# A change to a kernel

A Trainium2 kernel in Tile. Each change is traced through the code before it is run; then its result is given, and at the end why.

## The inputs

From the reference program:

~~~python
D_MODEL = 1024
BATCH = 1
SEQ = 512
DEPTH = 2
N_MIXERS = 2
S5_GROUP = 16
S5_GROUPS = D_MODEL // S5_GROUP
S5_STATE = 64
N_HEADS = 16
HEAD_DIM = D_MODEL // N_HEADS
IDX_HEADS = 8
IDX_DIM = 64
TOPK_MAX = 256
Q_BLOCK = 128
ROPE_THETA = 10000.0
D_FF = ((8 * D_MODEL // 3 + 255) // 256) * 256
N_S5 = (DEPTH + 1) // 2
N_DSA = DEPTH // 2
DSA_PROJ = 3 * D_MODEL + IDX_HEADS * IDX_DIM + IDX_DIM + IDX_HEADS
EPS = 1e-6
kernel_name = 'hybrid_s5_dsa_swiglu_trunk'
_drawn_inputs = setup_inputs
def setup_inputs(seed: int = 0) -> dict:
    key = jax.random.key(seed)
    ks = jax.random.split(key, 20)
    f32 = jnp.float32
    nrm = lambda k, shape, s: jax.random.normal(k, shape, f32) * s
    x = jax.random.normal(ks[0], (BATCH, SEQ, D_MODEL), f32)
    n_idx = jnp.arange(S5_STATE, dtype=f32)
    s5_lambda_re = -0.5 + nrm(ks[1], (N_S5, S5_GROUPS, S5_STATE), 0.01)
    s5_lambda_im = math.pi * n_idx[None, None, :] + nrm(ks[2], (N_S5, S5_GROUPS, S5_STATE), 0.01)
    s5_log_dt = jax.random.uniform(ks[3], (N_S5, S5_GROUPS), f32, math.log(1e-3), math.log(1e-1))
    s5_b_re = nrm(ks[4], (N_S5, S5_GROUPS, S5_STATE, S5_GROUP), (2 * S5_GROUP) ** -0.5)
    s5_b_im = nrm(ks[5], (N_S5, S5_GROUPS, S5_STATE, S5_GROUP), (2 * S5_GROUP) ** -0.5)
    s5_c_re = nrm(ks[6], (N_S5, S5_GROUPS, S5_GROUP, S5_STATE), (2 * S5_STATE) ** -0.5)
    s5_c_im = nrm(ks[7], (N_S5, S5_GROUPS, S5_GROUP, S5_STATE), (2 * S5_STATE) ** -0.5)
    s5_d = nrm(ks[8], (N_S5, D_MODEL), 1.0)
    s5_w_glu = nrm(ks[9], (N_S5, D_MODEL, 2 * D_MODEL), D_MODEL ** -0.5)
    dsa_w_in = nrm(ks[10], (N_DSA, D_MODEL, DSA_PROJ), D_MODEL ** -0.5)
    dsa_q_norm = 1.0 + nrm(ks[11], (N_DSA, HEAD_DIM), 0.02)
    dsa_k_norm = 1.0 + nrm(ks[12], (N_DSA, HEAD_DIM), 0.02)
    dsa_w_o = nrm(ks[13], (N_DSA, D_MODEL, D_MODEL), D_MODEL ** -0.5)
    ffn_w_gate_up = nrm(ks[14], (DEPTH, D_MODEL, 2 * D_FF), D_MODEL ** -0.5)
    ffn_w_down = nrm(ks[15], (DEPTH, D_FF, D_MODEL), D_FF ** -0.5)
    norm_mix = 1.0 + nrm(ks[16], (DEPTH, D_MODEL), 0.02)
    norm_ffn = 1.0 + nrm(ks[17], (DEPTH, D_MODEL), 0.02)
    return {'x': x, 's5_lambda_re': s5_lambda_re, 's5_lambda_im': s5_lambda_im, 's5_log_dt': s5_log_dt,
            's5_b_re': s5_b_re, 's5_b_im': s5_b_im, 's5_c_re': s5_c_re, 's5_c_im': s5_c_im,
            's5_d': s5_d, 's5_w_glu': s5_w_glu, 'dsa_w_in': dsa_w_in, 'dsa_q_norm': dsa_q_norm,
            'dsa_k_norm': dsa_k_norm, 'dsa_w_o': dsa_w_o, 'ffn_w_gate_up': ffn_w_gate_up,
            'ffn_w_down': ffn_w_down, 'norm_mix': norm_mix, 'norm_ffn': norm_ffn}
def setup_inputs(seed=0):
    import zlib
    import numpy as np
    out = dict(_drawn_inputs(seed))
    spreads = {}
    factors = {'s5_lambda_re': 8.0, 'dsa_q_norm': 8.0, 'dsa_k_norm': 8.0, 'norm_mix': 2.902}
    for name, (base, spread) in spreads.items():
        noise = np.random.default_rng([zlib.crc32(name.encode()), seed]).standard_normal(out[name].shape)
        drawn = base * np.exp(spread * noise) if base else spread * noise
        out[name] = jnp.asarray(drawn.astype(out[name].dtype))
    for name, factor in factors.items():
        out[name] = (out[name] * factor).astype(out[name].dtype)
    return out
~~~

## The kernel

This version passes the check below. Parts that the changes do not touch are left out, as marked.

~~~python
from contextlib import ExitStack
from functools import partial
import numpy as np
import concourse.bass as bass
import concourse.tile as tile
from concourse import mybir
from concourse.masks import make_identity
from concourse._compat import with_exitstack
F32 = mybir.dt.float32
F32R = mybir.dt.float32r
BF16 = mybir.dt.bfloat16
I32 = mybir.dt.int32
AF = mybir.ActivationFunctionType
ALU = mybir.AluOpType
AX = mybir.AxisListType
PSUM = bass.MemoryType.PSUM
P = 128
D = 1024
S = 512
KT = D // P
FF = 2816
FT = FF // P
EPS = 1e-6
TB = S // P
G = 64
H16 = 16
SP = 64
GP = G // 2
T8 = 8
NCH = S // T8
UN = 8
UGP = GP // UN
GLU_BLOCKS = (0, 5, 3, 2, 2, 2, 1, 1)
PIECES = ((0, 0, 0), (0, 3, 2), (0, 4, 2), (0, 4, 2), (1, 4, 3), (2, 4, 4), (1, 3, 2), (1, 3, 3))
VADD = (1, 2, 3, 4, 5, 6, 7)
WADD = ()
WSUB = ()
GLO = True
MACT = True
ROUND = 12582912.0
LOG2E = 1.4426950408889634
LN2_HI = 0.693359375
LN2_LO = -2.12194440e-4
EXPC = (1.9875691500e-4, 1.3981999507e-3, 8.3334519073e-3, 4.1665795894e-2, 1.6666665459e-1, 5.0000001201e-1)
TWO_PI = 0.6366197723675814
PIO2 = (1.5703125, 4.837512969970703125e-4, 7.549789948768648e-8)
SINC = (-1.9515295891e-4, 8.3321608736e-3, -1.6666654611e-1)
COSC = (2.443315711809948e-5, -1.388731625493765e-3, 4.166664568298827e-2)
NH = 16
HD = 64
IH = 8
TOPK = 128
FILL = -1.0e30
GONE = -3.0e38
NEG = 2.0**100
AHEAD = 2
NA = 15
NB = 4
def rope_consts():
    inv = (10000.0 ** (-np.arange(0, HD, 2) / HD)).astype(np.float32)
    ang = np.arange(S, dtype=np.float32)[:, None] * inv[None, :]
    cos = np.cos(ang).astype(np.float32)
    sin = np.sin(ang).astype(np.float32)
    return np.concatenate([cos, cos, -sin, sin], axis=1)
def braid(*steps):
    out, live = [None] * len(steps), list(enumerate(steps))
    while live:
        for it in list(live):
            try:
                next(it[1])
            except StopIteration as e:
                out[it[0]] = e.value
                live.remove(it)
    return out
class Small:
    def __init__(self, eng, pool, shape, tag):
        self.eng, self.pool, self.shape, self.tag, self.n = eng, pool, list(shape), tag, 0
    def new(self, dt=F32):
        self.n += 1
        return self.pool.tile(self.shape, dt, name=f"{self.tag}{self.n}")
    def tt(self, a, b, op, out=None):
        out = self.new() if out is None else out
        self.eng.tensor_tensor(out, a, b, op=op)
        return out
    def mul(self, a, b, out=None):
        return self.tt(a, b, ALU.mult, out)
    def add(self, a, b, out=None):
        return self.tt(a, b, ALU.add, out)
    def sub(self, a, b, out=None):
        return self.tt(a, b, ALU.subtract, out)
    def ts(self, a, s1, s2, op0, op1=None, out=None):
        out = self.new() if out is None else out
        if op1 is None:
            self.eng.tensor_scalar(out, a, s1, None, op0=op0)
        else:
            self.eng.tensor_scalar(out, a, s1, s2, op0=op0, op1=op1)
        return out
    def stt(self, a, s, b, op0, op1, out=None):
        out = self.new() if out is None else out
        self.eng.scalar_tensor_tensor(out, a, s, b, op0=op0, op1=op1)
        return out
    def exp_steps(self, x):
        x = self.ts(x, -87.0, 88.0, ALU.max, ALU.min)
        yield
        n = self.ts(x, LOG2E, ROUND, ALU.mult, ALU.add)
# ... lines 106 to 120 left out
    def exp(self, x):
        return braid(self.exp_steps(x))[0]
    def cos_sin_steps(self, th, out):
        ks, sq = (self.pool.tile([P, 2] + self.shape[1:], F32, name=n) for n in ("ks", "sq"))
# ... lines 125 to 172 left out
        a, b = (self.pool.tile([P, 2] + self.shape[1:], F32, name=f"cs{i}") for i in range(2))
# ... lines 174 to 178 left out
class Trunk:
    def __init__(self, tc, ctx):
        self.tc, self.nc = tc, tc.nc
        nc = tc.nc
        self.cp = ctx.enter_context(tc.tile_pool(name="const", bufs=1))
        self.xp = ctx.enter_context(tc.tile_pool(name="xp", bufs=1))
        self.hp = ctx.enter_context(tc.tile_pool(name="hp", bufs=1))
        self.wp = ctx.enter_context(tc.tile_pool(name="wp", bufs=3))
        self.ap = ctx.enter_context(tc.tile_pool(name="ap", bufs=1))
        self.tp = ctx.enter_context(tc.tile_pool(name="tp", bufs=2))
        self.pp = ctx.enter_context(tc.tile_pool(name="pp", bufs=4, space=PSUM))
        self.ident = self.cp.tile([P, P], F32, name="ident")
        make_identity(nc, self.ident)
        self.ones = self.cp.tile([P, P], F32, name="ones")
        nc.vector.memset(self.ones, 1.0)
        self.mean = self.cp.tile([P, 1], F32, name="mean")
        nc.vector.memset(self.mean, 1.0 / D)
        self.mhalf = self.cp.tile([P, 8], F32, name="mhalf")
# ... lines 197 to 199 left out
    def slot(self, tag, shape, name, dt=F32):
        return self.ap.tile(shape, dt, name=name, tag=tag)
    def scratch(self, k, shape, name, dt=F32):
        return self.xp.tile(shape, dt, name=name, tag=f"x{k}")
    def hslot(self, k, shape, name, dt=F32):
        return self.hp.tile(shape, dt, name=name, tag=f"h{k}")
    def tmp(self, tag, name=None):
        bufs = dict(A=2, B=2, ssq=1)[tag]
        return self.tp.tile([P, S], F32, name=name or tag, tag=tag, bufs=bufs)
    def acc(self, which=None):
        if which is None:
            self.turn = 1 - self.turn
            which = self.turn
        return self.pp.tile([P, S], F32, name=f"acc{which}", bufs=2)
    def tr(self):
        return self.pp.tile([P, S], F32, name="tr", bufs=2)
    def lg(self):
        return self.pp.tile([P, S], F32, name="lg", bufs=2)
    def wblock(self, src, nk, cols, lo_engine=None):
        nc = self.nc
        raw_t = self.wp.tile([P, KT * P], F32, name="w_raw", bufs=2)
        hi_t = self.wp.tile([P, KT * P], F32R, name="w_hi", bufs=3)
        lo_t = self.wp.tile([P, KT * P], F32R, name="w_lo", bufs=3)
        raw, hi, lo = (t[:, : nk * cols] for t in (raw_t, hi_t, lo_t))
        v = "p (k c) -> p k c"
        nc.sync.dma_start(out=raw.rearrange(v, k=nk), in_=src)
        nc.scalar.activation(hi, raw, AF.Copy)
        if lo_engine is None:
            nc.vector.tensor_tensor(lo, raw, hi, op=ALU.subtract)
        else:
            lo_engine.tensor_tensor(lo, raw, hi, op=ALU.subtract)
        return hi.rearrange(v, k=nk), lo.rearrange(v, k=nk)
    def mm3(self, out, whi, wlo, xx, start, stop):
        mm = self.nc.tensor.matmul
        mm(out, lhsT=whi, rhs=xx[:, 0], start=start, stop=False)
        mm(out, lhsT=whi, rhs=xx[:, 1], start=False, stop=False)
        mm(out, lhsT=wlo, rhs=xx[:, 0], start=False, stop=stop)
    def norm_split(self, gain):
        nc = self.nc
        h = []
        ssq = self.tmp("ssq")
        for k in range(KT):
            hk = self.hslot(k, [P, 2, S], f"h{k}", F32R)
            nc.scalar.activation(hk[:, 0], self.x[k], AF.Copy, scale=gain[:, k : k + 1])
            nc.vector.scalar_tensor_tensor(
                hk[:, 1], self.x[k], gain[:, k : k + 1], hk[:, 0], op0=ALU.mult, op1=ALU.subtract)
            if k == 0:
                nc.scalar.activation(ssq, self.x[k], AF.Square)
            else:
                sq = self.tmp("A", "sq")
                nc.scalar.activation(sq, self.x[k], AF.Square)
                nc.vector.tensor_tensor(ssq, ssq, sq, op=ALU.add)
            h.append(hk)
        pr = self.tr()
        for t in range(TB):
            nc.tensor.matmul(pr[:, t : t + 1], lhsT=ssq[:, t * P : (t + 1) * P], rhs=self.mean, start=True, stop=True)
        ms = self.cp.tile([P, TB], F32, name="ms")
        nc.vector.tensor_scalar(ms, pr[:, :TB], EPS, None, op0=ALU.add)
        rt = self.cp.tile([P, TB], F32, name="rt")
        nc.gpsimd.tensor_tensor(rt, ms, self.mhalf[:, :TB], op=ALU.pow)
        return h, rt
    def rinv_bcast(self, rt):
        nc = self.nc
        diag = self.tmp("A", "diag")
        for t in range(TB):
            nc.vector.tensor_scalar(diag[:, t * P : (t + 1) * P], self.ident, rt[:, t : t + 1], None, op0=ALU.mult)
        pb = self.tr()
        nc.tensor.matmul(pb, lhsT=self.ones, rhs=diag, start=True, stop=True)
        rinv = self.tmp("ssq", "rinv")
        nc.vector.tensor_copy(rinv, pb)
        return rinv
    def ffn(self, gain, w_gu, w_dn, after=None):
# ... lines 272 to 277 left out
        for f in range(NA):
            a.append(("a", f))
        for f in range(NA, FT):
            a.append(("b", (f - NA) // 2, (f - NA) % 2))
        at, big = [], {}
        for f in range(FT):
            ps = []
            for off in (0, FF):
                whi, wlo = self.wblock(gu[:, :, off + f * P : off + (f + 1) * P], KT, P)
                pt = self.acc()
                for k in range(KT):
                    self.mm3(pt, whi[:, k], wlo[:, k], h[k], k == 0, k == KT - 1)
                ps.append(pt)
            g = self.tmp("A", "g")
            nc.vector.tensor_tensor(g, ps[0], rinv, op=ALU.mult)
# ... lines 293 to 296 left out
            if a[f][0] == "a":
                t = self.slot(f"a{f}", [P, 2, S], f"f{f}", F32R)
            else:
                _, i, j = a[f]
                if i not in big:
# ... lines 302 to 304 left out
            nc.vector.tensor_tensor(t[:, 1], u, t[:, 0], op=ALU.subtract)
            at.append(t)
        for d in range(KT):
            pt = self.acc()
            f0 = 0
            for n in (8, 7, 7):
                whi, wlo = self.wblock(dn[:, f0 : f0 + n, d * P : (d + 1) * P], n, P)
                for j in range(n):
                    f = f0 + j
                    self.mm3(pt, whi[:, j], wlo[:, j], at[f], f == 0, f == FT - 1)
                f0 += n
            if after is not None and d > 0:
                after(d - 1)
            nc.vector.tensor_tensor(self.x[d], pt, self.x[d], op=ALU.add)
        if after is not None:
            after(KT - 1)
    def s5(self, gain_row, x_ap, lre, lim, ldt, b_re, b_im, c_re, c_im, d_ap, w_glu):
        nc, tc = self.nc, self.tc
        V, PL, AC, PE = nc.vector, nc.gpsimd, nc.scalar, nc.tensor
        ident = self.ident
        wg = w_glu.rearrange("(k p) f -> p k f", p=P)
        st = ExitStack()
        sp = st.enter_context(tc.tile_pool(name="s5s", bufs=1, side="right"))
        manual = ExitStack()
        E_ = mybir.EngineType
        manual.enter_context(tc.manual_schedule(engines={E_.PE, E_.DVE, E_.Activation, E_.Pool}))
        U = [self.hslot(i, [P, 16, NCH], f"U{i}") for i in range(4)]
        def Ug(g):
            return U[g // 16][:, g % 16]
# ... lines 334 to 339 left out
        Csw = sp.tile([P, G, H16], F32, name="Csw")
        Dd = self.hslot(7, [P, D], "Dd")
        pwt = sp.tile([P, 2, T8, GP], F32, name="pwt")
        qt = sp.tile([P, 2, T8, GP], F32, name="qt")
        qr, qi = qt[:, 0], qt[:, 1]
        qs = sp.tile([P, T8, GP], F32, name="qs")
        ephr = sp.tile([P, 6, GP], F32, name="ephr")
        ephi = sp.tile([P, 6, 2, GP], F32, name="ephi")
        r8 = sp.tile([P, GP], F32, name="r8")
# ... lines 349 to 351 left out
        ldt2 = sp.tile([GP, 2], F32, name="ldt2")
# ... lines 353 to 356 left out
        def load_x(j):
            for e in range(2):
                nc.sync.dma_start(out=xc[j][e * NCH : (e + 1) * NCH], in_=xv[e, :, j])
# ... lines 360 to 370 left out
        DR = P - 32
        nc.sync.dma_start(out=Dd[DR:], in_=d_ap.rearrange("(o d) -> o d", o=1).to_broadcast([32, D]))
        sgn = sp.tile([P, 1], F32, name="sgn")
        V.memset(sgn[:SP], 1.0)
        V.memset(sgn[SP:], -1.0)
        warm = sp.tile([P, 1], F32, name="warm")
        AC.activation(warm, self.mean, AF.Gelu_apprx_tanh)
        NG = UGP * 2 * H16
        CZ = [sp.tile([P, 2, UGP, 2, H16], F32, name=f"Cz{i}") for i in range(2)]
        MM = [self.slot(f"a{10 + i}", [P, T8, NG], f"M{i}") for i in range(2)]
        RT = self.scratch(7, [P, 2, UGP, NCH], "RT")
# ... lines 382 to 386 left out
        ldb = sp.tile([GP, 2, SP], F32, name="ldb")
        V.tensor_copy(ldb, ldt2.unsqueeze(2).to_broadcast([GP, 2, SP]))
        pp = self.lg()
# ... lines 390 to 392 left out
        prm = sp.tile([P, 3, GP], F32, name="prm")
        V.tensor_copy(prm.rearrange("p a b -> p (a b)"), pp[:, : 3 * GP])
        ss = sp.tile([P, T8 // 2], F32, name="ss")
        def square_tokens(j):
            junk = self.slot("a14", [P, D], "junk")
            AC.activation(junk, xc[j], AF.Square, accum_out=ss[:, j : j + 1])
        bi = self.scratch(2, [P, GP, H16], "bi")
        for i, t in ((0, Br), (1, bi)):
            pb = self.tr()
            for h in range(H16):
                PE.transpose(pb[:, h * GP : (h + 1) * GP], bst[i][:, :, h], ident[:GP, :GP])
            square_tokens(i)
            AC.activation(t, pb.rearrange("p (h g) -> p g h", h=H16), AF.Copy)
            for g2 in range(2):
                hs = slice(g2 * SP, (g2 + 1) * SP)
                PL.tensor_tensor(t[hs], t[hs], gb[hs, :, g2], op=ALU.mult)
        square_tokens(2)
        square_tokens(3)
# ... lines 411 to 413 left out
        ln = sp.tile(st2, F32, name="ln")
# ... lines 415 to 418 left out
        cs = sp.tile(st2, F32, name="cs")
        er = braid(sm.exp_steps(sm.mul(lr, dt)), sm.cos_sin_steps(sm.mul(li, dt), cs))[0]
        pw = [sp.tile([P, 3, GP], F32, name=f"pow{1 << i}") for i in range(3)]
        def two(a):
            return a.unsqueeze(1).to_broadcast(st2)
# ... lines 424 to 428 left out
        rj = sp.tile([P, T8 // 2], F32, name="rj")
        PL.tensor_tensor(rj, ss, self.mhalf[:, : T8 // 2], op=ALU.pow)
        PL.tensor_tensor(Bs, Br, bi, op=ALU.add)
        PL.tensor_tensor(Bd, bi, Br, op=ALU.subtract)
        dv = Dd[DR:].rearrange("p (g h) -> p g h", h=H16)
        PL.affine_select(out=dv, in_=dv, compare_op=ALU.is_equal, fill=0.0, base=-(P - H16 - DR),
                         pattern=[[0, G], [-1, H16]], channel_multiplier=1)
        t1 = self.scratch(3, [P, 2, T8 // 2, GP], "t1")
        t2 = self.scratch(4, [P, 2, T8 // 2, GP], "t2")
        def times(t, s0, d0, n, m):
            sh = [P, 2, n, GP]
            a, b = t1[:, :, :n], t2[:, :, :n]
            src = t[:, :, s0 : s0 + n]
            V.tensor_tensor(a, src, m[:, 0].unsqueeze(1).unsqueeze(1).to_broadcast(sh), op=ALU.mult)
            yield
            V.tensor_tensor(b, src[:, ::-1], m[:, 1:].unsqueeze(2).to_broadcast(sh), op=ALU.mult)
            yield
            V.tensor_tensor(t[:, :, d0 : d0 + n], a, b, op=ALU.add)
            yield
        def input_powers():
            a1, u1, u2 = (sp.tile(st2, F32, name=f"a1{i}") for i in range(3))
# ... lines 450 to 473 left out
        def rotation():
            e, co, si = er, cs[:, 0], cs[:, 1]
            for i in range(8):
                lv = i - 2
                s2 = sm.mul(si, si, sq[i % 2])
                o = (ephr[:, lv], ephi[:, lv, 1]) if lv >= 0 else cc[i]
                sm.stt(co, 2.0, si, ALU.mult, ALU.mult, o[1])
                yield
# ... lines 482 to 485 left out
                if i < 3:
                    e = sm.mul(e, e, r8 if i == 2 else None)
                co, si = o
        braid(input_powers(), rotation())
        def output_side(q):
            pc = self.acc()
            for k in range(4):
                PE.transpose(pc[:, k * P : (k + 1) * P], craw[:, q * 4 + k].rearrange("p a b -> p (a b)"), ident)
            return pc
        def output_side_out(q, pc, t, swap):
            for i in range(2):
                o, i_ = (slice(k * SP, (k + 1) * SP) for k in ((1 - i if swap else i), i))
                AC.activation(t[o, q * 32 : (q + 1) * 32].rearrange("p g h -> p (g h)"), pc[i_], AF.Copy, scale=sgn[o])
        xn = [self.slot(f"b{1 - i}", [P, G // 2, T8 // 2, H16], f"xn{i}") for i in range(2)]
        def normal(q):
            for j in range(T8 // 2):
                AC.activation(xn[q // 4][:, q % 4 * 8 : q % 4 * 8 + 8, j],
                              xc[j][:, q * P : (q + 1) * P].rearrange("p (g h) -> p g h", h=H16),
                              AF.Copy, scale=rj[:, j : j + 1])
        def tokens(q, dve=()):
            pu = self.tr()
            for i in range(4):
                g = q % 4 * 8 + 2 * i
                PE.transpose(pu[:, i * P : (i + 1) * P], xn[q // 4][:, g : g + 2].rearrange("p g j h -> p (g j h)"), ident)
            uv = U[q // 2][:, q % 2 * 8 : q % 2 * 8 + 8].rearrange("p (i g2) c -> p i g2 c", g2=2)
            pv = pu.rearrange("p (i e c) -> p i e c", i=4, e=2)
            for n, (g2, e) in enumerate(((0, 0), (0, 1), (1, 0), (1, 1))):
                o, i_ = uv[e * NCH : (e + 1) * NCH, :, g2], pv[g2 * NCH : (g2 + 1) * NCH, :, e]
                if n in dve:
                    V.tensor_copy(o, i_)
                else:
                    AC.activation(o, i_, AF.Copy)
        def powers():
            for n in (1, 2, 4):
                V.tensor_copy(pwt[:, :, n - 1], pw[n.bit_length() - 1][:, 0::2])
            for _ in times(pwt, 0, 2, 1, pw[1]):
                pass
            for _ in times(pwt, 0, 4, 3, pw[2]):
                pass
            V.tensor_tensor(t1[:, :, 0], pwt[:, :, 3], two(pw[2][:, 0]), op=ALU.mult)
            V.tensor_tensor(t2[:, :, 0], pwt[:, ::-1, 3], pw[2][:, 1:], op=ALU.mult)
            V.tensor_tensor(pwt[:, :, 7], t1[:, :, 0], t2[:, :, 0], op=ALU.add)
        def output_powers():
            for i in range(2):
                for g2 in range(2):
                    src = slice(g2 * SP, (g2 + 1) * SP)
                    dst = slice(i * SP, (i + 1) * SP)
                    AC.activation(pst[0][dst, :, g2::2], pwt[src, 0], AF.Copy)
                    AC.activation(pst[1][dst, :, g2::2], pwt[src, 1], AF.Copy, scale=(-1.0, 1.0)[i])
        sh4 = [P, UGP, T8, H16]
        flat = "p s h -> p (s h)"
        def tables(u):
            gs = slice(u * UGP, (u + 1) * UGP)
            def pw(t):
                return t[:, ::-1, gs].rearrange("p k g -> p g k").unsqueeze(3).to_broadcast(sh4)
            def tb(t):
                return t[:, gs].unsqueeze(2).to_broadcast(sh4)
            W = self.slot(f"a{8 + u % 2}", [P, 2, UGP, T8, H16], "W")
            k1 = self.scratch(0, sh4, "k1")
            k2 = self.scratch(1, sh4, "k2")
            V.tensor_tensor(k1, tb(Br), pw(qs), op=ALU.mult)
            V.tensor_tensor(k2, tb(Bs), pw(qi), op=ALU.mult)
            (PL if u in WSUB else V).tensor_tensor(W[:, 0], k1, k2, op=ALU.subtract)
            k2 = self.scratch(1, sh4, "k2")
            V.tensor_tensor(k2, tb(Bd), pw(qr), op=ALU.mult)
            (PL if u in WADD else V).tensor_tensor(W[:, 1], k1, k2, op=ALU.add)
            return W
        def turned(W):
            WT = self.slot("a12", [P, 2, UGP, P], "WT")
            for i in range(2):
                pt = self.tr()
                for j in range(UGP):
                    PE.transpose(pt[:, j * P : (j + 1) * P], W[:, i, j].rearrange(flat), ident)
                AC.activation(WT[:, i].rearrange("p a b -> p (a b)"), pt, AF.Copy)
            return WT
        def chunk_inputs(u, WT):
            ps = self.lg()
            S4 = ps.rearrange("p (i g c) -> p i g c", i=2, g=UGP)
            for i in range(2):
                for j in range(UGP):
                    for g2 in range(2):
                        hs = slice(g2 * SP, (g2 + 1) * SP)
                        PE.matmul(S4[hs, i, j], lhsT=WT[:, i, j, hs], rhs=Ug((u * UGP + j) * 2 + g2),
                                  start=True, stop=True)
            return S4
        def spread(u):
            cz = CZ[u % 2]
            for i in range(2):
                for g2 in range(2):
                    AC.activation(cz[g2 * SP : (g2 + 1) * SP, i, :, g2],
                                  Cst[i * SP : (i + 1) * SP, u * 8 + g2 : u * 8 + 8 : 2], AF.Copy)
        def lags(u, W):
            cz = CZ[u % 2]
            pk = self.tr()
            for j in range(UGP):
                o = pk[:, j * 2 * H16 : (j + 1) * 2 * H16]
                for i in range(2):
                    PE.matmul(o, lhsT=W[:, i, j].rearrange(flat), rhs=cz[:, i, j].rearrange("p a b -> p (a b)"),
                              start=i == 0, stop=i == 1)
            return pk
        def lags_out(u, pk):
            Kd = sp.tile([P, NG], F32, name="Kd", bufs=2)
            V.tensor_tensor(Kd, pk[:, :NG], Dd[:, u * NG : (u + 1) * NG], op=ALU.add)
            M = MM[u % 2]
            for i in range(T8):
                (AC if u == 0 and i % 2 and MACT else nc.sync).dma_start(out=M[0 : (i + 1) * H16, i], in_=Kd[(T8 - 1 - i) * H16 : P])
        def turns(u):
            gs = slice(u * UGP, (u + 1) * UGP)
            E = self.tp.tile([P, 2, UGP, NCH], F32, name="E", tag="A")
            PL.memset(E[:, 0, :, 0:1], 1.0)
            PL.memset(E[:, 1, :, 0:1], 0.0)
            for i in range(6):
                n = 1 << i
                sh = [P, 2, UGP, n]
                e1t = sp.tile([P, 2, UGP, NCH // 2], F32, name="e1")
                e2t = sp.tile([P, 2, UGP, NCH // 2], F32, name="e2")
                e1, e2 = e1t[:, :, :, :n], e2t[:, :, :, :n]
                mr = ephr[:, i, gs].unsqueeze(1).unsqueeze(3).to_broadcast(sh)
                mi = ephi[:, i, :, gs].unsqueeze(3).to_broadcast(sh)
                PL.tensor_tensor(e1, E[:, :, :, :n], mr, op=ALU.mult)
                PL.tensor_tensor(e2, E[:, ::-1, :, :n], mi, op=ALU.mult)
                PL.tensor_tensor(E[:, :, :, n : 2 * n], e1, e2, op=ALU.add)
            return E
        def turns_out(u, E):
            gs = slice(u * UGP, (u + 1) * UGP)
            ES = self.tp.tile([P, 2, UGP, NCH], F32, name="ES", tag="B")
            AC.activation(ES[:, 0], E[:, 1], AF.Copy)
            AC.activation(ES[:, 1], E[:, 1], AF.Copy, scale=-1.0)
            AC.activation(RT[:, u % 2, :, 1:], r8[:, gs].unsqueeze(2).to_broadcast([P, UGP, NCH - 1]), AF.Copy)
            return ES
        def scan(u, S4, E, ES, between=None):
            sh = [P, 2, UGP, NCH]
            X = self.scratch(5 + u % 2, [P, UGP, 2, NCH], "X")
            PL.memset(X[:, :, :, 0:1], 0.0)
            z1 = self.scratch(2, sh, "z1")
            z2 = self.scratch(3, sh, "z2")
# ... lines 622 to 635 left out
            for i in range(2):
                for g2 in range(2):
                    hs = slice(g2 * SP, (g2 + 1) * SP)
                    V.tensor_tensor(X[i * SP : (i + 1) * SP, :, g2, 1:], z1[hs, i, :, : NCH - 1],
                                    z2[hs, i, :, : NCH - 1], op=ALU.add)
            return X
        def readout(u, eng):
            VV = self.slot("a13", [P, 8, T8, H16], "VV")
            for b in range(2):
                g0 = u * 8 + b * 4
                v = VV[:, b * 4 : b * 4 + 4]
                def tb(t):
                    return t[:, g0 : g0 + 4].unsqueeze(2).to_broadcast(sh4)
                def pw(t):
                    return t[:, :, g0 : g0 + 4].rearrange("p k g -> p g k").unsqueeze(3).to_broadcast(sh4)
                k3 = self.scratch(5 + max(u % 2, u == 0), sh4, "k3")
                eng.tensor_tensor(v, tb(Cst), pw(pst[0]), op=ALU.mult)
                eng.tensor_tensor(k3, tb(Csw), pw(pst[1]), op=ALU.mult)
                (PL if u in VADD else eng).tensor_tensor(v, v, k3, op=ALU.add)
            return VV
        def outputs(u, b, X, VV):
            Mv = MM[u % 2].rearrange("p i (g h) -> p i g h", h=H16)
            py = self.acc()
            for j in range(4):
                o = py[:NCH, j * P : (j + 1) * P]
                PE.matmul(o, lhsT=Ug(u * 8 + b * 4 + j), rhs=Mv[:, :, b * 4 + j], start=True, stop=False)
                PE.matmul(o, lhsT=X[:, b * 2 + j // 2, j % 2], rhs=VV[:, b * 4 + j].rearrange("p i h -> p (i h)"),
                          start=False, stop=True)
            return py
        def gelu(b, py, yg):
            AC.activation(yg[:, :, b * 4 : b * 4 + 4].rearrange("p i g h -> p g i h"),
                          py[:NCH].rearrange("p (g i h) -> p g i h", g=4, i=T8), AF.Gelu_apprx_tanh)
        y = []
        def out(u, yg):
            pt = self.tr()
            for i in range(T8):
                PE.transpose(pt[:, i * NCH : (i + 1) * NCH], yg[:, i].rearrange("p g h -> p (g h)"), ident[:NCH, :NCH])
            yk = self.slot(f"a{u}", [P, 2, S], f"y{u}", F32R)
            pv = pt.rearrange("p (i c) -> p i c", c=NCH)
            hi = yk[:, 0].rearrange("p (c i) -> p i c", i=T8)
            lo = yk[:, 1].rearrange("p (c i) -> p i c", i=T8)
            AC.activation(hi, pv, AF.Copy)
            V.tensor_tensor(lo, pv, hi, op=ALU.subtract)
            y.append(yk)
        part, cut = {}, {}
        order = [(d, i) for d in reversed(range(KT)) for i in range(2)]
        cuts = [u for u in range(UN) for _ in range(GLU_BLOCKS[u])]
        cut.update(zip(order, cuts))
        ready = []
        done = [0]
        def refill():
            while len(ready) < min(len(order), done[0] + 3):
                n = len(ready)
                d, i = order[n]
                ready.append(self.wblock(wg[:, 0 : cuts[n], i * D + d * P : i * D + (d + 1) * P], cuts[n], P,
                                         PL if GLO else None))
        def glu_parts():
            for n, (d, i) in enumerate(order):
                whi, wlo = ready[n]
                if d // 2 not in part:
                    part[d // 2] = self.slot(f"b{d // 2}", [P, 2, 2, S], "part")
                pt = self.acc()
                for k in range(cuts[n]):
                    self.mm3(pt, whi[:, k], wlo[:, k], y[k], k == 0, k == cuts[n] - 1)
                    if k < cuts[n] - 1:
                        yield
                AC.activation(part[d // 2][:, d % 2, i], pt, AF.Copy)
                done[0] += 1
                yield
        def glu_sum(d, i, k0, k1):
            whi, wlo = self.wblock(wg[:, k0:k1, i * D + d * P : i * D + (d + 1) * P], k1 - k0, P)
            pt = self.acc()
            for k in range(k0, k1):
                self.mm3(pt, whi[:, k - k0], wlo[:, k - k0], y[k], k == k0, k == k1 - 1)
            return pt
        fill = glu_parts()
        def filler(n):
            for _ in range(n):
                next(fill, None)
        pc = [output_side(q) for q in range(2)]
        for q in range(2):
            output_side_out(q, pc[q], Cst, False)
        normal(0)
        tokens(0)
        spread(0)
        W = {0: tables(0)}
        E = {0: turns(0)}
        powers()
        PL.tensor_tensor(Dd[DR:], Dd[DR:], gb[DR:].rearrange("p a b c -> p (a b c)"), op=ALU.mult)
        WT = turned(W[0])
        S4 = {0: chunk_inputs(0, WT)}
        ES = {0: turns_out(0, E[0])}
        pk = lags(0, W[0])
        output_powers()
        for q in range(2):
            output_side_out(q, pc[q], Csw, True)
        W[1] = tables(1)
        VV = readout(0, PL)
        normal(1)
        tokens(1)
        spread(1)
        normal(2)
        for u in range(UN):
            more = u + 1 < UN
            X = scan(u, S4[u], E[u], ES[u], partial(lags_out, u, pk) if u == 0 else None)
            f = PIECES[u]
            if more:
                WT = turned(W[u + 1])
            if u + 2 < UN:
                tokens(u + 2)
            if more:
                S4[u + 1] = chunk_inputs(u + 1, WT)
            filler(f[0])
            if more:
                pk = lags(u + 1, W[u + 1])
                lags_out(u + 1, pk)
            filler(f[1])
            yg = self.slot("a14", [NCH, T8, 8, H16], "yg")
            for b in range(2):
                gelu(b, outputs(u, b, X, VV), yg)
            if more:
                E[u + 1] = turns(u + 1)
            if u + 2 < UN:
                W[u + 2] = tables(u + 2)
                spread(u + 2)
            if more:
                VV = readout(u + 1, V)
            refill()
            filler(f[2])
            out(u, yg)
            if more:
                ES[u + 1] = turns_out(u + 1, E[u + 1])
            for q in range(2 * u + 3, min(2 * u + 5, UN)):
                normal(q)
            refill()
            filler(GLU_BLOCKS[u] * u - sum(f))
        manual.close()
        xr = []
        xt = x_ap.rearrange("(t p) d -> p t d", p=P)
        for t in range(TB):
            r = self.slot(f"a{8 + t}", [P, D], f"xr{t}")
            nc.sync.dma_start(out=r, in_=xt[:, t])
            xr.append(r)
        self.x = []
        for k in range(KT):
            xk = self.xp.tile([P, S], F32, name=f"xk{k}", tag=f"x{k}")
            px = self.tr()
            for t in range(TB):
                PE.transpose(px[:, t * P : (t + 1) * P], xr[t][:, k * P : (k + 1) * P], ident)
            AC.activation(xk, px, AF.Copy)
            self.x.append(xk)
        for d in range(KT):
            ps = []
            for i in (1, 0):
                ps.append(glu_sum(d, i, cut[d, i], KT))
            sg = self.tmp("A", "sg")
            vl = self.tmp("B", "vl")
            V.tensor_tensor(sg, ps[0], part[d // 2][:, d % 2, 1], op=ALU.add)
            AC.activation(sg, sg, AF.Sigmoid)
            V.tensor_tensor(vl, ps[1], part[d // 2][:, d % 2, 0], op=ALU.add)
            V.tensor_tensor(vl, vl, sg, op=ALU.mult)
            V.tensor_tensor(self.x[d], self.x[d], vl, op=ALU.add)
        st.close()
    def rope(self, out, src, tab, t, nh, a, b):
        nc = self.nc
        H = HD // 2
        cosb = tab[:, t, 0:HD].unsqueeze(1).to_broadcast([P, nh, HD])
        nc.vector.tensor_tensor(a, src, cosb, op=ALU.mult)
        half = "p n (s d) -> p n s d"
        sinb = tab[:, t, HD : 2 * HD].rearrange("p (s d) -> p s d", s=2).unsqueeze(1).to_broadcast([P, nh, 2, H])
        nc.vector.tensor_tensor(b.rearrange(half, s=2), src.rearrange(half, s=2)[:, :, ::-1], sinb, op=ALU.mult)
        nc.vector.tensor_tensor(out, a, b, op=ALU.add)
    def dsa(self, gain, w_in, qg, kg, w_o, rope_ap):
        nc, tc = self.nc, self.tc
        V, PL, AC, PE = nc.vector, nc.gpsimd, nc.scalar, nc.tensor
# ... lines 811 to 813 left out
        sp = st.enter_context(tc.tile_pool(name="dsas", bufs=1, side="right", reuse_waits="tile"))
# ... lines 815 to 817 left out
        H = HD // 2
        for i, g in ((1, qg), (2, kg)):
            gbt = sp.tile([P, HD], F32, name=f"rope_g{i}")
            nc.sync.dma_start(out=gbt, in_=g.rearrange("(o d) -> o d", o=1).to_broadcast([P, HD]))
            for dst, src in ((slice(0, HD), slice(0, HD)), (slice(HD, HD + H), slice(H, HD)),
                             (slice(HD + H, 2 * HD), slice(0, H))):
                n = dst.stop - dst.start
                V.tensor_tensor(rtab[:, i, :, dst], rtab[:, 0, :, dst],
                                gbt[:, src].unsqueeze(1).to_broadcast([P, TB, n]), op=ALU.mult)
        itab, qtab, ktab = rtab[:, 0], rtab[:, 1], rtab[:, 2]
        masks = [sp.tile([P, (b + 1) * P], F32, name=f"mask{b}") for b in range(TB)]
        V.memset(masks[0], 0.0)
        PL.affine_select(out=masks[0], in_=masks[0], compare_op=ALU.is_ge, fill=-NEG, base=0,
                         pattern=[[-1, P]], channel_multiplier=1)
        r2 = sp.tile([P, TB], F32, name="r2")
        V.tensor_tensor(r2, rt, rt, op=ALU.mult)
        wsc = sp.tile([P, TB], F32, name="wsc")
        V.tensor_scalar(wsc, r2, float(IH**-0.5 * HD**-0.5), None, op0=ALU.mult)
        V.tensor_scalar(r2, r2, 1.0 / HD, None, op0=ALU.mult)
        wi = sp.tile([P, TB, IH], F32, name="wi")
        nsq = sp.tile([P, TB, NH], F32, name="nsq")
# ... lines 839 to 844 left out
        def weights(c0, n):
            nk = min(KT, KT * P // n)
            out = []
            for k0 in range(0, KT, nk):
                m = min(nk, KT - k0)
                whi, wlo = self.wblock(win[:, k0 : k0 + m, c0 : c0 + n], m, n, PL)
                out += [(whi[:, j], wlo[:, j]) for j in range(m)]
            return out
        def project(w, t, n):
            pt = self.acc(proj_bank[0])
            ts = slice(t * P, (t + 1) * P)
            for k, (whi, wlo) in enumerate(w):
                for i, (l, ww) in enumerate(((0, whi), (1, whi), (0, wlo))):
                    PE.matmul(pt[:, :n], lhsT=h[k][:, l, ts], rhs=ww, start=(k == 0 and i == 0),
                              stop=(k == KT - 1 and i == 2))
                if k == KT // 2 - 1:
                    yield
            return pt
        def whole(g):
            while True:
                try:
                    next(g)
                except StopIteration as e:
                    return e.value
        def head_norm(src, nh, t, out, scale):
            sqv = self.tmp("B", "hn_sq")[:, : nh * HD].rearrange("p (h d) -> p h d", d=HD)
            ms = sp.tile([P, 4], F32, name="hn_ms", bufs=2)
            for i in range(nh):
                AC.activation(sqv[:, i], src[:, i], AF.Square, accum_out=ms[:, i : i + 1])
            PL.tensor_scalar(ms[:, :nh], ms[:, :nh], r2[:, t : t + 1], EPS, op0=ALU.mult, op1=ALU.add)
            pw = sp.tile([P, 4], F32, name="hn_pw", bufs=2)
            PL.tensor_tensor(pw[:, :nh], ms[:, :nh], self.mhalf[:, :nh], op=ALU.pow)
            PL.tensor_scalar(out, pw[:, :nh], rt[:, t : t + 1], scale, op0=ALU.mult, op1=ALU.mult)
        def hv(ap, nh):
            return ap[:, : nh * HD].rearrange("p (h d) -> p h d", d=HD)
        def rope(src, tab, t, nh):
            ab = self.tmp("A", "rope_ab")
            ro = sp.tile([P, 4 * HD], F32, name="ro", bufs=3)
            self.rope(hv(ro, nh), src, tab, t, nh, hv(ab, nh), hv(ab[:, S // 2 :], nh))
            return ro
        def put_T(ro, t):
            pt = self.tr()
            for i in range(2):
                PE.transpose(pt[:, i * P : (i + 1) * P], ro[:, i * P : (i + 1) * P], self.ident)
            v = pt[:, : 2 * P].rearrange("p (i c) -> p i c", i=2)
            return v[:HD], v[HD:]
        half = slice(0, HD), slice(HD, P)
        def put_q(dst, ro, t, odd=1):
            ts = slice(t * P, (t + 1) * P)
            for e, v in enumerate(put_T(ro, t)):
                hi, lo = half[e * odd], half[1 - e * odd]
                AC.activation(dst[e][hi, :, ts], v, AF.Copy)
                V.tensor_tensor(dst[e][lo, :, ts], v, dst[e][hi, :, ts], op=ALU.subtract)
        def put_k(dst, low, ro, t):
            ts = slice(t * P, (t + 1) * P)
            for e, v in enumerate(put_T(ro, t)):
                AC.activation(dst[e][half[e], :, ts], v, AF.Copy)
                AC.activation(dst[e][half[1 - e], :, ts], v, AF.Copy)
                V.tensor_tensor(low[half[e], :, ts], v, dst[e][half[e], :, ts], op=ALU.subtract)
        def index_heads():
# ... lines 905 to 911 left out
            for t in range(TB):
                ts = slice(t * P, (t + 1) * P)
                pt = whole(project(w, t, n))
                put_q(qi[1], rope(hv(pt, 4), itab, t, 4), t, 0)
                kp = pt[:, 4 * HD : 5 * HD].rearrange("p (h d) -> p h d", d=HD)
                kf = sp.tile([P, 1], F32, name="kf", bufs=2)
# ... lines 918 to 920 left out
                V.tensor_scalar(wi[:, t], pt[:, 5 * HD : n], wsc[:, t : t + 1], None, op0=ALU.mult)
                pk = self.tr()[:HD, :P]
                PE.transpose(pk, kr, self.ident)
                AC.activation(ki[:HD, 0, ts], pk, AF.Copy)
                AC.activation(ki[HD:, 0, ts], pk, AF.Copy)
                V.tensor_tensor(ki[:HD, 1, ts], pk, ki[:HD, 0, ts], op=ALU.subtract)
        def score():
            for b in range(1, TB):
                L = (b + 1) * P
                sc = masks[b]
                for i in range(IH):
                    q = qi[i // 4][i % 2][:, (i % 4) // 2, b * P : L]
                    ps = self.lg()
                    PE.matmul(ps[:, :L], lhsT=q, rhs=ki[:, 0, :L], start=True, stop=False)
                    PE.matmul(ps[:, :L], lhsT=q[:HD], rhs=ki[:HD, 1, :L], start=False, stop=True)
                    rl = sp.tile([P, S], F32, name="pe", bufs=4)
                    AC.activation(rl[:, :L], ps[:, :L], AF.Relu)
                    if i == 0:
                        V.tensor_scalar(sc, rl[:, :L], wi[:, b, 0:1], None, op0=ALU.mult)
                    else:
                        V.scalar_tensor_tensor(sc, rl[:, :L], wi[:, b, i : i + 1], sc, op0=ALU.mult, op1=ALU.add)
                    if i == IH - 1:
                        PL.affine_select(out=sc[:, b * P : L], in_=sc[:, b * P : L], compare_op=ALU.is_ge, fill=FILL,
                                         base=0, pattern=[[-1, P]], channel_multiplier=1)
                    yield
        def select():
            for b in range(1, TB):
                sc = masks[b]
                for r in range(TOPK // 8):
                    m8 = sp.tile([P, 8], F32, name="m8", bufs=4)
                    V.max(m8, sc)
                    V.match_replace(out=sc, in_to_replace=m8, in_values=sc, imm_value=GONE)
                    if r == TOPK // 8 - 1:
                        V.tensor_scalar(sc, sc, GONE / 2, -NEG, op0=ALU.is_gt, op1=ALU.mult)
                    yield
        def values(s):
            w = weights(2 * D + s * 4 * HD, 4 * HD)
            for t in range(TB):
                pt = whole(project(w, t, 4 * HD))
                AC.activation(vv[t][:, s * 4 * HD : (s + 1) * 4 * HD], pt[:, : 4 * HD], AF.Copy, scale=rt[:, t : t + 1])
                yield
        qk = {}
        late = []
        def flush():
            while late:
                late.pop()()
        def queries_keys(s):
# ... lines 968 to 971 left out
            for j in range(2 * TB):
# ... lines 973 to 980 left out
                else:
                    fk = sp.tile([P, 4], F32, name="fk", bufs=2)
# ... lines 983 to 986 left out
                flush()
                late.append(nxt)
                yield
        oo = []
        def outputs(s):
            if s == 2:
                return [self.slot(t, [P, 2, S], f"o{t}", F32R) for t in ("a10", "a11")]
            ob = self.slot({0: "b0", 1: "b1", 3: "b3"}[s], [P, 2, 2, S], f"ob{s}", F32R)
            return [ob[:, 0], ob[:, 1]]
        steps = [(s, b, i) for s in range(4) for b in range(TB) for i in range(4)]
        rs = sp.tile([P, 4, TB, 4], F32, name="rs")
        prob, po = {}, {}
        def scores(n):
            s, b, i = steps[n]
            q, k, kl = qk[s]
            L = (b + 1) * P
            bs = slice(b * P, L)
            pr, e = i // 2, i % 2
            pl = self.lg()
            PE.matmul(pl[:, :L], lhsT=q[e][:, pr, bs], rhs=k[e][:, pr, :L], start=True, stop=False)
            PE.matmul(pl[:, :L], lhsT=q[e][half[e], pr, bs], rhs=kl[half[e], pr, :L], start=False, stop=True)
            pe = sp.tile([P, S], F32, name="pe", bufs=4)
            nm = sp.tile([P, 1], F32, name="nm", bufs=4)
            V.tensor_tensor_reduce(out=pe[:, :L], in0=pl[:, :L], in1=masks[b], scale=nsq[:, b, s * 4 + i : s * 4 + i + 1],
                                   scalar=-GONE, op0=ALU.add, op1=ALU.min, accum_out=nm)
            sm = sp.tile([P, 1], F32, name="sm", bufs=4)
            AC.activation(pe[:, :L], pe[:, :L], AF.Exp, bias=nm, scale=-1.0, accum_out=sm)
            V.reciprocal(rs[:, s, b, i : i + 1], sm)
            prob[n] = pe
        def turn(n):
            s, b, i = steps[n]
            L = (b + 1) * P
            pt = self.tr()
            pe = prob.pop(n)
            for j in range(b + 1):
                PE.transpose(pt[:, j * P : (j + 1) * P], pe[:, j * P : (j + 1) * P], self.ident)
            pT = sp.tile([P, S], F32, name="pT", bufs=3)
            AC.activation(pT[:, :L], pt[:, :L], AF.Copy)
            prob[n] = pT
        def weigh(n):
            s, b, i = steps[n]
            if i == 0:
                po[s, b] = self.acc(1)
            pT = prob.pop(n)
            for j in range(b + 1):
                PE.matmul(po[s, b][:, i * HD : (i + 1) * HD], lhsT=pT[:, j * P : (j + 1) * P],
                          rhs=vv[j][:, (s * 4 + i) * HD : (s * 4 + i + 1) * HD], start=(j == 0), stop=(j == b))
            if i == 3:
                ot = self.tmp("B", "ot")
                V.tensor_tensor(hv(ot, 4), hv(po[s, b], 4), rs[:, s, b].unsqueeze(2).to_broadcast([P, 4, HD]), op=ALU.mult)
                po[s, b] = ot
        def finish(n):
# ... lines 1039 to 1041 left out
            if b == 0:
                oo.extend(outputs(s))
            bs = slice(b * P, (b + 1) * P)
            ot = po[s, b]
            pt = self.tr()
            for pr in range(2):
                PE.transpose(pt[:, pr * P : (pr + 1) * P], ot[:, pr * P : (pr + 1) * P], self.ident)
# ... lines 1049 to 1053 left out
        def attend(n):
            for d, f in stages:
                if 0 <= n + d < len(steps):
                    f(n + d)
        def out_proj(half):
            for d in range(KT):
                whi, wlo = self.wblock(wo[:, half * 4 : half * 4 + 4, d * P : (d + 1) * P], 4, P)
                pt = self.acc(0)
                for j in range(4):
                    self.mm3(pt, whi[:, j], wlo[:, j], oo[half * 4 + j], j == 0, j == 3)
                    if j == 1:
                        flush()
                        yield
                V.tensor_tensor(self.x[d], pt, self.x[d], op=ALU.add)
                yield
        def mix(a, b, na, nb):
            live = True
            while live:
                live = False
                for g, n in ((a, na), (b, nb)):
                    for _ in range(n):
                        live = next(g, self) is not self or live
# ... lines 1076 to 1096 left out
    def store(self, out, k):
        nc = self.nc
        pt = self.tr()
        for t in range(TB):
            nc.tensor.transpose(pt[:, t * P : (t + 1) * P], self.x[k][:, t * P : (t + 1) * P], self.ident)
        o = self.tmp("A", "o")
        nc.scalar.activation(o, pt, AF.Copy)
        nc.sync.dma_start(out=out.rearrange("(t p) d -> p t d", p=P)[:, :, k * P : (k + 1) * P],
                          in_=o.rearrange("p (t c) -> p t c", c=P))
# ... lines 1106 to 1109 left out
):
# ... lines 1111 to 1113 left out
    grow = m.cp.tile([3 * KT, P], F32, name="grow")
    for i, a in enumerate((norm_ffn[0], norm_mix[1], norm_ffn[1])):
        nc.sync.dma_start(out=grow[i * KT : (i + 1) * KT], in_=a.rearrange("(k p) -> k p", p=P))
    gains = m.cp.tile([P, 3 * KT], F32, name="gains")
# ... lines 1118 to 1123 left out
_INS = [
# ... lines 1125 to 1128 left out
_OUTS = [((1, 512, 1024), "float32")]
def kernel(**inputs):
# ... lines 1131 to 1139 left out
    for name, a in named.items():
        arrays[f"in_{name}_dram"] = a
        args.append(nc.dram_tensor(f"in_{name}_dram", a.shape, _mybir.dt.from_np(a.dtype), kind="ExternalInput").ap())
    for i, (shape, dtype) in enumerate(_OUTS):
        dt = _mybir.dt.from_np(_np.dtype(dtype))
        args.append(nc.dram_tensor(f"out_{i}_dram", shape, dt, kind="ExternalOutput").ap())
# ... lines 1146 to 1150 left out
~~~

## The check

Each version is built for the chip and then run in the instruction-level simulator with its race detector on. The run must end, and the outputs must be finite and agree with the reference within bounds. A version can fail by a data race, a semaphore race, a deadlock, NaN or inf, wrong values, a read of memory that it has not written, or a refusal by the build. The simulator fills memory that was never written with NaN and refuses most reads of bytes that still belong to an earlier tile. Tile gives a tile its slot at its first write; tiles of one tag take their slots in the order in which the code first writes them, while other ready work may be reordered; a deadlock over slots is found when the kernel is built. The race detector takes semaphore waits and drains, with what follows from them, as order. Queue order serves between TensorE's matmuls and transposes, except in the row-tile case below; on another engine it does not order a compute instruction's write after an earlier compute instruction's read, whatever the distance. It also counts as data races, when nothing orders them, two engines on one PSUM bank and 32-partition quadrant, reads included; two matmuls from different row tiles of one tiling mode into one bank and quadrant; and two Pool instructions in which different Q7 cores both read or both write the same 16 partitions, the cores being counted from each operand's start partition. A wait on an engine's compute instruction covers its earlier compute instructions. Most reads of SBUF or PSUM bytes last written under another tensor's name are refused, padding included.

## Change 1, to the kernel above

~~~diff
--- before.py
+++ after.py
@@ -30,8 +30,9 @@
 NCH = S // T8
 UN = 8
 UGP = GP // UN
-GLU_BLOCKS = (0, 5, 3, 2, 2, 2, 1, 1)
-PIECES = ((0, 0, 0), (0, 3, 2), (0, 4, 2), (0, 4, 2), (1, 4, 3), (2, 4, 4), (1, 3, 2), (1, 3, 3))
+GLU_BLOCKS = (0, 4, 4, 2, 2, 1, 1, 2)
+WARM = {}
+PIECES = ((0, 0, 0), (0, 2, 1), (0, 4, 2), (0, 3, 2), (0, 4, 3), (0, 3, 2), (0, 3, 3), (0, 7, 4))
 VADD = (1, 2, 3, 4, 5, 6, 7)
 WADD = ()
 WSUB = ()
@@ -678,17 +679,28 @@
             V.tensor_tensor(lo, pv, hi, op=ALU.subtract)
             y.append(yk)
         part, cut = {}, {}
-        order = [(d, i) for d in reversed(range(KT)) for i in range(2)]
+        order = [(d, i) for i in range(2) for d in reversed(range(KT))]
         cuts = [u for u in range(UN) for _ in range(GLU_BLOCKS[u])]
         cut.update(zip(order, cuts))
-        ready = []
-        done = [0]
+        groups, n = [], 0
+        while n < len(order):
+            m = n + 1
+            while m < len(order) and cuts[m] == cuts[n] and order[m][1] == order[n][1] and (m - n + 1) * cuts[n] <= KT:
+                m += 1
+            groups.append((n, m))
+            n = m
+        ready, done = {}, [0]
+        fetched = [0]
         def refill():
-            while len(ready) < min(len(order), done[0] + 3):
-                n = len(ready)
-                d, i = order[n]
-                ready.append(self.wblock(wg[:, 0 : cuts[n], i * D + d * P : i * D + (d + 1) * P], cuts[n], P,
-                                         PL if GLO else None))
+            while fetched[0] < min(len(groups), done[0] + 3):
+                n, m = groups[fetched[0]]
+                fetched[0] += 1
+                d, i = order[m - 1]
+                whi, wlo = self.wblock(wg[:, 0 : cuts[n], i * D + d * P : i * D + (d + m - n) * P], cuts[n], (m - n) * P,
+                                       PL if GLO else None)
+                for b in range(n, m):
+                    c = slice((m - 1 - b) * P, (m - b) * P)
+                    ready[b] = whi[:, :, c], wlo[:, :, c]
         def glu_parts():
             for n, (d, i) in enumerate(order):
                 whi, wlo = ready[n]
@@ -700,7 +712,8 @@
                     if k < cuts[n] - 1:
                         yield
                 AC.activation(part[d // 2][:, d % 2, i], pt, AF.Copy)
-                done[0] += 1
+                if n + 1 == groups[done[0]][1]:
+                    done[0] += 1
                 yield
         def glu_sum(d, i, k0, k1):
             whi, wlo = self.wblock(wg[:, k0:k1, i * D + d * P : i * D + (d + 1) * P], k1 - k0, P)
@@ -712,6 +725,11 @@
         def filler(n):
             for _ in range(n):
                 next(fill, None)
+        def warm_up(at):
+            if WARM.get(at):
+                pt = self.tr()
+                for _ in range(WARM[at]):
+                    PE.transpose(pt[:, :P], ident, ident)
         pc = [output_side(q) for q in range(2)]
         for q in range(2):
             output_side_out(q, pc[q], Cst, False)
@@ -722,6 +740,7 @@
         E = {0: turns(0)}
         powers()
         PL.tensor_tensor(Dd[DR:], Dd[DR:], gb[DR:].rearrange("p a b c -> p (a b c)"), op=ALU.mult)
+        warm_up("w")
         WT = turned(W[0])
         S4 = {0: chunk_inputs(0, WT)}
         ES = {0: turns_out(0, E[0])}
@@ -746,19 +765,19 @@
             if more:
                 S4[u + 1] = chunk_inputs(u + 1, WT)
             filler(f[0])
-            if more:
-                pk = lags(u + 1, W[u + 1])
-                lags_out(u + 1, pk)
             filler(f[1])
+            warm_up(u)
             yg = self.slot("a14", [NCH, T8, 8, H16], "yg")
             for b in range(2):
                 gelu(b, outputs(u, b, X, VV), yg)
             if more:
+                pk = lags(u + 1, W[u + 1])
                 E[u + 1] = turns(u + 1)
             if u + 2 < UN:
                 W[u + 2] = tables(u + 2)
                 spread(u + 2)
             if more:
+                lags_out(u + 1, pk)
                 VV = readout(u + 1, V)
             refill()
             filler(f[2])
~~~

### Trace

1. The diff, hunk by hunk.
 - `GLU_BLOCKS` and `PIECES` get new numbers; `WARM = {}` is added.
 - `order` becomes i-major: all d with i=0, then all d with i=1. This moves the moment each `part` tile (tags b0 to b3) is first written.
 - `groups` merges neighbouring blocks into one `wblock` (tags w_raw, w_hi, w_lo); `ready` becomes a dict, and `fetched` is added.
 - `done` counts groups instead of blocks.
 - `warm_up` adds a possible `tr` tile and transposes, called at "w" and at each u.
 - `lags(u+1)` moves after `outputs`, and `lags_out(u+1)` after `tables`/`spread` (tag tr, `Kd`, `MM`).

2. The counts. 0+4+4+2+2+1+1+2 = 16 = len(order). `cuts` is 1 for n=0..3, 2 for 4..7, 3 for 8,9, 4 for 10,11, 5 for 12, 6 for 13 and 7 for 14,15. The group test `(m - n + 1) * cuts[n] <= KT` gives (0,4), (4,8), (8,10), (10,12), (12,13), (13,14), (14,15), (15,16). For (4,8), m=7 gives 4*2=8, accepted, and m=8 has another cut.

3. Do the wide blocks fit the weight tiles? The elements per partition are 1*512, 2*512=1024, 3*256=768, 4*256=1024, then 5, 6, 7 and 7 times 128. All are at most KT*P = 1024, so `t[:, : nk * cols]` stays inside.

4. Are the columns right? For (0,4) the d values are 7,6,5,4. `d, i = order[m - 1]` gives d=4, and the source spans columns 4*128 to 8*128. For b=0, `c` is 384:512, which is d=7; for b=3 it is 0:128, which is d=4. `whi[:, k]` is then [P, 128], a legal lhsT. The indexing is right.

5. Can `ready[n]` be missing? `refill()` runs at the end of u=0 and fetches three groups, which cover n=0..9. At u=1 four steps run. `done[0]` becomes 1 when n=3 ends (4 == groups[0][1]), and later refills add groups. With at most three groups outstanding, w_hi and w_lo (bufs=3) suffice. After n=15 `done` is 8 and the loop ends without another index. Closed.

6. Are the y inputs there? n with cut c runs in trip u=c and reads y[0..c-1], which earlier trips appended through `out`. The steps total c*GLU_BLOCKS[c]: 4, 8, 6, 8, 5, 6, 14. The PIECES sums are 3, 6, 5, 7, 5, 6, 11, each no larger. Closed.

7. `part` against other users of tags b0 to b3. `part[d // 2] = self.slot(f"b{d // 2}", ...)` comes from pool `ap`, bufs=1. `xn = [self.slot(f"b{1 - i}", ...) for i in range(2)]` puts xn[0] on b1 and xn[1] on b0. `normal(q)` writes xn[q // 4] on ScalarE, and `tokens(q)` reads it on TensorE.
 So b0 holds xn[1] for q=4..7, and b1 holds xn[0] for q=0..3. The calls are:
 - `normal`: 0, 1, 2 before the loop; 3, 4 at the end of u=0; 5, 6 at the end of u=1; 7 at the end of u=2.
 - `tokens`: 0, 1 before the loop; then u+2 in trip u, so tokens(3) at u=1, tokens(4) at u=2, tokens(5) at u=3, tokens(6) at u=4 and tokens(7) at u=5.

8. When is each part tile first written now? Its writer is `AC.activation(part[d // 2][:, d % 2, i], pt, AF.Copy)`, at the last step of block n. New order: n=0 is d=7 (b3), n=2 is d=5 (b2), n=4 is d=3 (b1), n=6 is d=1 (b0).
 Steps 1 to 4 run at u=1: b3 and b2. At u=2, `filler(f[1])` with 4 runs steps 5 to 8 (n=4 and n=5), so b1 is written then. tokens(3), the last reader of xn[0], was issued at u=1, so b1 closes.
 `filler(f[2])` with 2 runs steps 9 and 10, which are block n=6, so b0 is first written for part[0] in the middle of trip u=2.

9. Is xn[1] finished by then? In trip 2 only tokens(4) has been issued. normal(7), which writes xn[1], stands after that filler in the same trip, and tokens(5), (6) and (7) stand in trips 3, 4 and 5. xn[1] was first written at normal(4), at the end of u=0, so it owns the single b0 slot. part[0] therefore needs a slot whose holder still has later accessors: normal(7) on ScalarE and three trips of TensorE transposes.

10. Could those accessors be pulled ahead of the part[0] write? The code is under `tc.manual_schedule(engines={E_.PE, E_.DVE, E_.Activation, E_.Pool})`, which names ScalarE and TensorE, so their order is the written one. On ScalarE the part[0] copy precedes normal(7). The copy waits for the release of xn[1]; that release waits for normal(7), which is behind the copy. This is a cycle. Even without normal(7), tokens(7) of u=5 needs its earlier ScalarE work, which is also behind the copy.

11. How did the old order avoid it? There d=1 was n=12, with cut 5, first written in trip 5. tokens(7) is issued in that trip before `filler(f[0])`. Blocks with d=3 were n=8, in trip 3, after tokens(3). The old sequence met b0 only after its last reader, so the i-major order is what removes that condition.

12. The moved `lags`. lags(u+1) reads W[u+1] and CZ[(u+1)%2], while tables(u+2) and spread(u+2) write the slots of parity u. No `tr` tile is taken between `lags` and `lags_out`, so its two buffers suffice. `lags_out(u+1)` writes MM[(u+1)%2], while outputs(u) reads MM[u%2]. Closed.

13. `warm_up`: `WARM.get(at)` is None for every key, so no tile and no instruction appears.

14. Weighing. Addressing, weight buffers and the lag move close. The b0 slot does not: with bufs=1, part[0] is wanted in trip 2 while xn[1] is used until trip 5, and the ScalarE order puts the waiter ahead of an access it waits for. This holds on any schedule that keeps the written engine order, so the forecast is a slot deadlock found when the kernel is built. No value or race is reached before it.

Verdict before the run: it deadlocks (chance of passing: 4 in 100).

### Result

The version deadlocked.

~~~text
DeadlockException: Deadlock detected!
Tile xr2_2036 (needed by I-2037, InstDMACopy from kernel.py::796) is waiting for a slot of tag 'a10' of pool 'ap' (bufs=1); all of that tag's slots are held by M0_142.
Tile xr3_2038 (needed by I-2039, InstDMACopy from kernel.py::796) is waiting for a slot of tag 'a11' of pool 'ap' (bufs=1); all of that tag's slots are held by M1_143.
Tile part_1136 (needed by I-1144, InstActivation from kernel.py::714) is waiting for a slot of tag 'b0' of pool 'ap' (bufs=1); all of that tag's slots are held by xn1_378.
Tile tr_1198 (needed by I-1199, InstMatmult from kernel.py::559) is waiting for a slot of tag 'tr' (without tag= or offset=, a tile's tag is its name) of pool 'pp' (bufs=2); all of that tag's slots are held by tr_1145, tr_1192.
Tile w_raw_1733 (needed by I-1736, InstDMACopy from kernel.py::226) is waiting for a slot of tag 'w_raw' (without tag= or offset=, a tile's tag is its name) of pool 'wp' (bufs=2); all of that tag's slots are held by w_raw_1336, w_raw_1535.
If the tiles on a line above must be live at the same time, raise bufs= for their tag or give some of them another tag.
  line 1165, in kernel: with _tile.TileContext(nc, schedule_with_timeline_sim=True) as tc:
~~~

## Trying a fix

Steps 8 to 10 found this: part_1136 is part[0], stuck at I-1144 on tag 'b0' (bufs=1) held by xn1_378. A repair must keep both d=1 and d=0 until trip 5, after tokens(7), while retaining same-i neighbours for the merged blocks.

~~~diff
--- before.py
+++ after.py
@@ -680,5 +680,5 @@
             y.append(yk)
         part, cut = {}, {}
-        order = [(d, i) for i in range(2) for d in reversed(range(KT))]
+        order = [(d, i) for ds in ((7, 6, 5, 4), (3, 2), (1, 0)) for i in range(2) for d in ds]
         cuts = [u for u in range(UN) for _ in range(GLU_BLOCKS[u])]
         cut.update(zip(order, cuts))
~~~

Tag b0 is now first written by n=12, in trip 5 after tokens(7); b1 by n=8 in trip 3, b2 and b3 still in trip 1. The eight groups keep their bounds and descend by one d within one i, so widths stay at most 1024. Cuts and step counts are unchanged. A hidden fault in the moved lags or in left-out lines remains the chief risk, and looks small. Chance of passing: 88 in 100.

The patched version passed the check.

The run confirms that the build ends and that the outputs and races pass the check; the patched version was not run on a chip. The patch cures the fault: the first write of b0 now has no access to the old tile behind it. It gives up the full i-major order, but keeps the wide groups and the moved `lags`, neither tested alone. No other printed tag needed mending. The order is one way to mend it, so "must" above is too strong: the message also offers a larger `bufs=` or another tag, and neither was tried.

## Why change 1 failed

The rule is that a bufs=1 slot stays held until its tile's last accessor, and an engine in manual order cannot run an access placed behind a waiting one. The first half comes from the language's slot release; the deadlock bears out the second. Before the change, d-major order kept d=1 and d=0 behind every use of xn[1].

The other four lines of the message are likely consequences of the stopped ScalarE.

On a chip. The build stops while the instructions are being ordered, so no program exists and nothing reaches a chip.

The trace in hindsight. The forecast before the first run was right. Step 8 decided it by placing the first write of b0 in trip 2; steps 9 and 10 found the accesses behind it.

One loose point is in step 5: "runs at the end of u=0 and fetches three groups". A `refill()` also stands earlier in u=0, before `filler(f[2])`, and that one fetches all three groups; the later call finds `fetched[0]` already 3. The coverage n=0..9 stands. Step 1 is also loose in saying that the first write of each `part` tile moves: block n=0 is d=7 in both orders, so part[3] on b3 is still written first, in trip 1.

Step 10 took the written order from the name `manual_schedule`, whose rule is not printed; the result is in keeping with it. The patched version keeps the moved `lags` and the wide groups and passed, which supports steps 3 to 6 and 12 as far as the check goes.

To carry over. When a change reorders work whose results share a bufs=1 tag with an earlier tile, find the trip of the new first write and list every later access to the old tile. Any access behind that write on the same manually ordered engine closes a cycle, and so does an access on another engine that waits, directly or through other work, for something behind that write.
